# A change to a kernel

A Trainium2 kernel in raw Bass. Each change is traced through the code before it is run; then its result is given, and at the end why.

## The inputs

From the reference program:

~~~python
D_MODEL = 1024
BATCH = 1
SEQ = 256
DEPTH = 1
N_MEM = 256
EPS = 1e-6
S5_WIDTH = D_MODEL // 2
S5_GROUP = 16
S5_GROUPS = S5_WIDTH // S5_GROUP
S5_STATE = 64
DT_MIN = 1e-3
DT_MAX = 1e-1
M_WIDTH = D_MODEL // 2
M_HEADS = 4
M_HEAD_DIM = M_WIDTH // M_HEADS
M_CONV = 4
M_CHUNK = 128
X_HEADS = 4
X_HEAD_DIM = D_MODEL // X_HEADS
D_FF = ((8 * D_MODEL // 3 + 255) // 256) * 256
FFN_CONV = 3
IN_WIDTHS = (S5_WIDTH, M_WIDTH, M_WIDTH, M_WIDTH, M_WIDTH, M_HEADS, M_HEADS, 2 * D_MODEL)
IN_WIDTH = sum(IN_WIDTHS)
DEPTH_2 = 2
Q_BLOCK = 128
LN_EPS = 1e-5
RMS_EPS = 1e-5
N_BUCKETS = 32
MAX_DISTANCE = 2048
N_BIAS_COLS = 16
A_HEADS = 4
A_QK = 64
A_V = 128
B_PAIRS = ((128, 1), (512, 4), (2048, 16))
B_HEADS = 4
B_DIM = 64
C_HEADS = 8
C_KV_GROUPS = 2
C_DIM = 64
CMP_LEN = 32
CMP_STRIDE = 16
CMP_HIDDEN = 256
SLC_BLOCK = 64
SLC_TOP_N = 16
SLC_Q_CHUNK = 32
WIN_SIZE = 512
D_HEADS = 8
D_Q_LORA = 384
D_KV_LORA = 256
D_NOPE = 64
D_ROPE = 32
D_V = 64
ROPE_THETA = 10000.0
CONV_W = 3
def setup_inputs(seed=0):
    out = dict(first_inputs(seed))
    for name, value in second_inputs(seed + 1).items():
        if name != "x":
            out[name + "_2"] = value
    return out
def setup_inputs(seed=0):
    import zlib
    import numpy as np
    out = dict(_drawn_inputs(seed))
    spreads = {}
    factors = {'s5_lam_re': 64.0,
     's5_lam_im': 41.72,
     's5_b_re': 60.504,
     's5_b_im': 59.528,
     's5_c_re': 58.384,
     's5_c_im': 59.496,
     's5_log_dt': 43.184,
     's5_b_glu': 8.0,
     'm_conv_b': 8.0,
     'm_b_i': 8.0,
     'm_norm_g': 4.997,
     'b_gate': 8.0,
     'x_norm_g': 8.0,
     'mem_norm_g': 8.0,
     'f_norm_g': 3.629,
     'f_conv_b': 7.372,
     'ev_lambda_2': 3.395,
     'ev_subln_2': 8.0,
     'od_cmp_pe_2': 8.0,
     'od_q_norm_2': 8.0,
     'od_kv_norm_2': 8.0,
     'ffn_conv_b_2': 8.0}
    for name, (base, spread) in spreads.items():
        noise = np.random.default_rng([zlib.crc32(name.encode()), seed]).standard_normal(out[name].shape)
        drawn = base * np.exp(spread * noise) if base else spread * noise
        out[name] = jnp.asarray(drawn.astype(out[name].dtype))
    for name, factor in factors.items():
        out[name] = (out[name] * factor).astype(out[name].dtype)
    return out
~~~

## The kernel

This version passes the check below. Parts that the changes do not touch are left out, as marked.

~~~python
import math
from contextlib import ExitStack
import concourse.bass as bass
from concourse import mybir
F32 = mybir.dt.float32
F32R = mybir.dt.float32r
BF16 = mybir.dt.bfloat16
I32 = mybir.dt.int32
ACT = mybir.ActivationFunctionType
ALU = mybir.AluOpType
AX = mybir.AxisListType
P = 128
SEQ, D, NT, KD = 256, 1024, 2, 8
# ... lines 14 to 16 left out
FT = FF // P
FI = FT // 2
# ... lines 19 to 24 left out
LAM_INIT = 0.8 - 0.6 * math.exp(0.0)
# ... lines 26 to 42 left out
class Sem:
    def __init__(self, h):
        self.h, self.made, self.seen = h, 0, {}
    def inc(self, n=1):
        self.made += n
        return self.h, n
    def last(self):
        return self.h, self.made
    def at(self, n):
        return self.h, n
    def next(self, who, n=1):
        self.seen[who] = self.seen.get(who, 0) + n
        return self.h, self.seen[who]
# ... lines 56 to 62 left out
class Kernel:
    def __init__(self, nc, ins, out):
        self.nc, self.I, self.out = nc, ins, out
        self.T, self.A, self.V, self.G, self.S = nc.tensor, nc.scalar, nc.vector, nc.gpsimd, nc.sync
# ... lines 67 to 75 left out
        self.s_gb, self.s_lp, self.s_w2 = sem("s_gate_bias_in"), sem("s_lambda_in"), sem("s_w2_in")
# ... lines 77 to 81 left out
        self.s_hi, self.s_lo, self.s_unit = sem("s_w_high"), sem("s_w_low"), sem("s_unit_done")
# ... lines 83 to 88 left out
        self.s_max, self.s_tb, self.s_final, self.s_zero = sem("s_row_max"), sem("s_table"), sem("s_final_norm"), sem("s_zeros")
        self.s_lam, self.s_lexp, self.s_subln = sem("s_lambda"), sem("s_lambda_exp"), sem("s_subln")
# ... lines 91 to 97 left out
    def setup_memory(self):
        nc = self.nc
        self.X = self.sb("X", [P, NT, D])[:, :, :]
# ... lines 101 to 121 left out
    def place(self, at, *dims):
        n = math.prod(dims)
        assert at + n <= self.arena_cols, (at, n)
        return shaped(self.ar[:, at:at + n], dims)
# ... lines 126 to 134 left out
    def a1(self, ins):
        ins.then_inc(*self.s_act.inc())
        self.A.wait_ge(*self.s_act.last())
    def v1(self, ins):
        ins.then_inc(*self.s_dve.inc())
        self.V.wait_ge(*self.s_dve.last())
    def g1(self, ins):
        ins.then_inc(*self.s_pool.inc())
        self.G.wait_ge(*self.s_pool.last())
    def done(self, eng, ins, s):
        ins.then_inc(*s.inc())
        eng.wait_ge(*s.last())
# ... lines 147 to 151 left out
    def filled(self, mm, b, also=(), by=None):
        by = by or self.s_filled[b]
        mm.then_inc(*by.inc())
# ... lines 155 to 172 left out
        A = self.A
# ... lines 174 to 184 left out
        A = self.A
# ... lines 186 to 188 left out
        V = self.V
# ... lines 190 to 215 left out
        A = self.A
# ... lines 217 to 229 left out
        V = self.V
# ... lines 231 to 243 left out
        V = self.V
# ... lines 245 to 250 left out
    def block1_memory(self):
        p = self.place
# ... lines 253 to 275 left out
    def early_units(self):
        I = self.I
# ... lines 278 to 294 left out
    def sync_loads(self):
        S, I = self.S, self.I
        S.dma_start(self.X[:, 0, :], I["x"][0, 0:P]).then_inc(*self.s_x0.inc(16))
        S.dma_start(self.X[:, 1, :], I["x"][0, P:2 * P]).then_inc(*self.s_x1.inc(16))
        S.dma_start(self.cst[:, :], I["cst"]).then_inc(*self.s_cst.inc(16))
# ... lines 300 to 315 left out
        for b, vs in enumerate(VECS):
            r = 0
            for name, k in vs:
                src = flat[name] if name in flat else chunk(I[name][0])
                eng = S if n % 2 else self.A
                eng.dma_start(self.VR[r:r + k, b, :], src).then_inc(*self.s_vec.inc(16))
                r += k
                n += 1
        S.dma_start(self.ld2[0:S5N, :], I["s5_log_dt"][0].rearrange("(n g) -> n g", g=2)).then_inc(*self.s_vec.inc(16))
        self.sync_ring(0)
        S.wait_ge(*self.s_vec.last())
    def sync_block1(self):
        S, I = self.S, self.I
        for u in range(1, 7):
            self.sync_ring(u)
        S.dma_start(self.MEM, I["mem"][0].rearrange("(t p) d -> p t d", p=P)).then_inc(*self.s_mem.inc(16))
# ... lines 332 to 336 left out
    def sync_ring(self, u):
# ... lines 338 to 342 left out
        self.S.dma_start(self.ring_view(u), src).then_inc(*self.s_ring[s].inc(16))
# ... lines 344 to 549 left out
    def act_block1(self):
        A = self.A
# ... lines 552 to 555 left out
        self.act_rms(self.X, self.W1, self.W1scr, self.ss_x, self.s_x1.at(16))
# ... lines 557 to 614 left out
        A = self.A
# ... lines 616 to 634 left out
    def act_mlstm_decay(self):
        A, m = self.A, self.mls
        A.wait_ge(*m["g"].next("A"))
        self.a1(A.activation(self.lse, self.fx, ACT.Abs))
        self.a1(A.activation(self.lse, self.lse, ACT.Exp, scale=-1.0))
        self.done(A, A.activation(self.lse, self.lse, ACT.Ln, bias=1.0), m["lse"])
    def act_mlstm_exp(self):
        A, m = self.A, self.mls
        A.wait_ge(*m["e"].next("A"))
        self.done(A, A.activation(self.E, self.E, ACT.Exp), m["eexp"])
        A.wait_ge(*m["wst"].next("A"))
        self.a1(A.activation(self.iw, self.iw, ACT.Exp))
        self.a1(A.activation(self.em, self.em, ACT.Exp, scale=-1.0))
        self.done(A, A.activation(self.wst, self.wst, ACT.Exp), m["wexp"])
    def act_silu(self, i):
        A, m = self.A, self.mls
# ... lines 651 to 653 left out
        A = self.A
        A.wait_ge(*self.drained(self.s5y_fills[c4]))
        self.done(A, A.activation(self.yS[:, c4, :], self.yS[:, c4, :], ACT.Gelu_apprx_tanh), self.s5sem["y"])
    def dve_block1(self):
        V, ps = self.V, self.ps
        s5 = self.s5sem
        self.done(V, V.memset(self.zb[:, :], 0.0), self.s_zb)
        self.dve_rms(self.X, self.W1, self.ss_x, D, RMS_EPS_1)
# ... lines 662 to 716 left out
    def dve_exp(self, x, out, s=None):
        v, v1 = self.V, self.v1
# ... lines 719 to 723 left out
        v1(v.tensor_scalar(n, n, magic, None, ALU.subtract))
# ... lines 725 to 731 left out
    def dve_s5_prepare(self):
        v, v1 = self.V, self.v1
# ... lines 734 to 742 left out
        v1(v.tensor_scalar(k, k, magic, None, ALU.subtract))
# ... lines 744 to 777 left out
        v1(v.tensor_tensor(ci, ci, t1, ALU.subtract))
# ... lines 779 to 790 left out
    def dve_s5_c(self):
        v, v1, ps = self.V, self.v1, self.ps
# ... lines 793 to 799 left out
        v1(v.tensor_tensor(t0, t0, t1, ALU.subtract))
        v1(v.tensor_tensor(t1, Cr, cib, ALU.mult))
        self.drain(v, v.tensor_tensor(t2, Ci, crb, ALU.mult), self.cn_fill)
        v1(v.scalar_tensor_tensor(t1, t1, -1.0, t2, ALU.mult, ALU.subtract))
        self.Cs = (t0, t1)
    def dve_s5_scan(self, c4):
        v, v1, s5 = self.V, self.v1, self.s5sem
# ... lines 807 to 821 left out
        v1(v.tensor_tensor(zi, zi, t1, ALU.subtract))
# ... lines 823 to 830 left out
        v1(v.tensor_tensor(xr, xr, t1, ALU.subtract))
# ... lines 832 to 852 left out
    def dve_gates_decay(self):
        v, m = self.V, self.mls
        v.wait_ge(*m["lse"].next("V"))
        self.done(v, v.tensor_tensor(self.lf, self.lf, self.lse, ALU.subtract), m["lf"])
    def dve_gates_rows(self):
        v, v1, m, ps = self.V, self.v1, self.mls, self.ps
# ... lines 859 to 863 left out
        v1(v.tensor_tensor(c4(self.a8), self.ig, c4(self.bcum), ALU.subtract))
        self.done(v, v.tensor_tensor(self.dg, bc(self.ident, 1, [P, 8, P]), bc(self.a8, 2, [P, 8, P]), ALU.mult), m["dg"])
    def dve_gates_max(self):
        v, v1, m, ps = self.V, self.v1, self.mls, self.ps
# ... lines 868 to 871 left out
        v1(v.tensor_reduce(amax, AR[:, 0:4, :], AX.X, ALU.max))
        self.drain(v, v.tensor_tensor(E, AR, bc(self.cst[:, C_MASK:C_MASK + P], 1, [P, 8, P]), ALU.add), f)
        v1(v.tensor_reduce(rm, E, AX.X, ALU.max))
# ... lines 875 to 878 left out
        self.done(v, v.tensor_tensor(E, E, bc(rm, 2, [P, 8, P]), ALU.subtract), m["e"])
        v1(v.tensor_tensor(self.iw, mp, rm, ALU.subtract))
        v1(v.tensor_tensor(self.em, self.bcum, rm, ALU.add))
        self.done(v, v.tensor_tensor(self.wst, self.a8[:, 0:4], amax, ALU.subtract), m["wst"])
    def dve_conv_qk(self, i):
        v, v1, qk, qkp = self.V, self.v1, self.qk, self.qkp
# ... lines 885 to 896 left out
        v, v1, m, ps = self.V, self.v1, self.mls, self.ps
# ... lines 898 to 906 left out
    def dve_mlstm_values(self):
        v, v1, m, ps = self.V, self.v1, self.mls, self.ps
# ... lines 909 to 930 left out
        v1(v.tensor_reduce(self.ss_m, self.sq, AX.X, ALU.add))
# ... lines 932 to 934 left out
    def pool_block1(self):
        G, I = self.G, self.I
        for b in self.Bf:
            self.g1(G.memset(b, 0.0))
        for i, name in enumerate(("s5_b_re", "s5_b_im")):
            v = I[name][0].rearrange("(n g) p h -> g p n h", g=2)
            for g in range(2):
                G.dma_start(self.Bf[i][64 * g:64 * g + 64, :, 16 * g:16 * g + 16], v[g]).then_inc(*self.s_s5in.inc(16))
        for i, name in enumerate(("s5_c_re", "s5_c_im")):
            v = I[name][0].rearrange("(c m) h p -> (m h) c p", c=4)
            for g in range(2):
                G.dma_start(self.Cn[i][:, :, g, :], v).then_inc(*self.s_s5in.inc(16))
        G.dma_start(self.gbias[:, 0:4], I["m_b_i"][0].partition_broadcast(P)).then_inc(*self.s_gb.inc(16))
        G.dma_start(self.gbias[:, 4:8], I["m_b_f"][0].partition_broadcast(P)).then_inc(*self.s_gb.inc(16))
        self.done(G, G.memset(self.qkp[:, :, 0:3], 0.0), self.s_pads)
        self.done(G, G.memset(self.va[:, :, :, 128:129], 1.0), self.s_pads)
        self.pool_s5_tables()
    def pool_s5_tables(self):
        g, g1 = self.G, self.g1
        g.wait_ge(*self.s5sem["w"].next("G"))
# ... lines 955 to 957 left out
        for e in range(8):
# ... lines 959 to 963 left out
            g1(g.tensor_tensor(self.Tr[:, :, hi], self.Tr[:, :, hi], tm, ALU.subtract))
# ... lines 965 to 974 left out
            g1(g.tensor_tensor(pr, pr, wi, ALU.subtract))
# ... lines 976 to 991 left out
        self.iw, self.em, self.wst, self.den = self.sm(8), self.sm(8), self.sm(4), self.sm(8)
        self.sync_loads()
        self.pe_block1()
        self.sync_block1()
        self.act_block1()
        self.dve_block1()
        self.pool_block1()
    def late_memory(self):
        self.early.close()
        self.raw = self.sb("raw", [P, RAW, SLOT])
        self.w2p = self.sb("w_parts", [P, 2, 2, SLOT], F32R)
        self.hTr = self.sb("hT_parts", [P, 2, KD, SEQ], F32R)[:, :, :, :]
        self.gTr = self.sb("gT_parts", [P, 2, 2, 2, SEQ], F32R)
        self.arena_cols = 26624
        self.over = {}
        for at in (8192, 14336, 16774):
            with ExitStack() as c:
                c.enter_context(self.nc.sbuf_tensor(f"below{at}", [P, at], F32))
                self.over[at] = c.enter_context(self.nc.sbuf_tensor(f"parts{at}", [P, 2, SLOT], F32R))
        self.ar = self.sb("arena_late", [P, self.arena_cols])
        self.hparts = (self.hTr[:, 0], self.hTr[:, 1])
        self.att_at, self.bt_at = 0, self.arena_cols - NCLS * 256
    def late_units(self):
        I = self.I
        self.lu = lu = []
        def unit(w, c0, k=KD, per=256, split=True):
            lu.append(((k, per), lambda v: [(v, w.rearrange("(k p) n -> p k n", p=P)[:, :, c0:c0 + per])], 1, split))
            return len(lu) - 1
        def ffn(w_up, w_down, first):
            up, down = w_up.rearrange("(k p) n -> p k n", p=P), w_down.rearrange("(k p) n -> p k n", p=P)
            at = {}
            def add(n, i):
                if n == "d":
                    lu.append(((2, D), lambda v: [(v, down[:, 2 * i:2 * i + 2, :])], 1, True))
                else:
                    c0 = 256 * (i + FI * (first if n == "a" else 1 - first))
                    lu.append(((KD, 256), lambda v: [(v, up[:, :, c0:c0 + 256])], 1, True))
                at[n, i] = len(lu) - 1
            add("a", 0)
            add("b", 0)
            add("a", 1)
            for i in range(1, FI):
                add("b", i)
                add("d", i - 1)
                if i < FI - 1:
                    add("a", i + 1)
            add("d", FI - 1)
            return at
        wk = I["od_w_in_2"][0].rearrange("(k p) n -> p k n", p=P)
        self.u_wq = [unit(I["x_wq"][0], c * 256) for c in range(4)]
        self.u_wo = [unit(I["x_wo"][0], c * 256) for c in range(4)]
        self.u_ffn = [ffn(I["f_w_up"][0], I["f_w_down"][0], 0)]
        self.ev_order = [4, 5, 0, 1, 2, 3, *range(6, 15)]
        at = {c: unit(I["ev_w_in_2"][0], c * 256) for c in self.ev_order}
        self.u_ev, self.ev_first = [at[c] for c in range(15)], at[4]
        self.u_evo = [unit(I["ev_w_out_2"][0], c * 256, k=6) for c in range(4)]
        self.u_ffn.append(ffn(I["ffn_w_up_2"][0], I["ffn_w_down_2"][0], 1))
        self.u_od = [unit(I["od_w_in_2"][0], 1280 + c, per=n) for c, n in ((0, 256), (256, 256), (512, 184))]
        self.u_kv = []
        for kv in range(2):
            lu.append(((KD, 256), lambda v, kv=kv: [
                (v[:, :, 64 * j:64 * j + 64], wk[:, :, 512 + 128 * kv + 64 * (j // 2):576 + 128 * kv + 64 * (j // 2)])
                for j in range(4)], 4, True))
            self.u_kv.append(len(lu) - 1)
        self.u_uq = [unit(I["od_w_uq_2"][0], 0, 3, 512, False), unit(I["od_w_uq_2"][0], 512, 3, 256, False)]
        self.u_uk, self.u_uv = unit(I["od_w_uk_2"][0], 0, 2, 512, False), unit(I["od_w_uv_2"][0], 0, 2, 512, False)
        self.u_cmp, self.u_q, self.u_k = [], [], []
        for i in range(4):
            kv, half = divmod(i, 2)
            if i < 2:
                lu.append(((KD, 2, 2, 64), lambda v, u=i: [
                    (v[:, :, m, g, :], wk[:, :, g * 256 + (2 * u + m) * 64:g * 256 + (2 * u + m) * 64 + 64])
                    for m in range(2) for g in range(2)], 4, True))
                self.u_q.append(len(lu) - 1)
            else:
                lu.append(((KD, 256), lambda v, c0=768 + 128 * (i - 2): [
                    (v[:, :, 128 * b:128 * b + 128], wk[:, :, c0 + 256 * b:c0 + 128 + 256 * b]) for b in range(2)], 2, True))
                self.u_k.append(len(lu) - 1)
            w1 = I["od_cmp_w1_2"][0, kv].rearrange("(j p) n -> p j n", p=P)
            lu.append(((8, 256), lambda v, w1=w1, half=half: [(v, w1[:, 8 * half:8 * half + 8, :])], 1, False))
# ... lines 1072 to 1080 stand in the diff
            self.raw_count.append(sums[u % RAW])
            self.split_no.append(n_split)
            if split:
                n_split += 1
                if u not in self.aside:
                    self.slot[u] = len(kept) % 2
                    self.before[u] = kept[-2] if len(kept) >= 2 else None
                    kept.append(u)
    def parts_of(self, u):
        n = math.prod(self.lu[u][0])
        if u in self.aside:
            a = self.over[self.aside[u]]
            return a[:, 0, 0:n], a[:, 1, 0:n]
        s = self.slot[u]
        return self.w2p[:, s, 0, 0:n], self.w2p[:, s, 1, 0:n]
    def raw_view(self, u):
        dims = self.lu[u][0]
        return shaped(self.raw[:, u % RAW, 0:math.prod(dims)], dims)
    def raw_in(self, u):
        return self.s_raw[u % RAW].at(self.raw_count[u])
    def unit_done(self, u):
        return self.s_unit.at(u + 1)
    def sync_unit(self, u):
        S = self.S
        if u >= RAW:
            if self.lu[u - RAW][3]:
                S.wait_ge(*self.s_lo.at(2 * self.split_no[u - RAW] + 2))
            else:
                S.wait_ge(*self.unit_done(u - RAW))
        for dst, src in self.lu[u][1](self.raw_view(u)):
            S.dma_start(dst, src).then_inc(*self.s_raw[u % RAW].inc(16))
    def act_split(self, u):
        if u >= len(self.lu) or not self.lu[u][3]:
            return
        A, (high, _) = self.A, self.parts_of(u)
        h = math.prod(self.lu[u][0]) // 2
        A.wait_ge(*self.raw_in(u))
        if self.before.get(u) is not None:
            A.wait_ge(*self.unit_done(self.before[u]))
        for i in range(2):
            c = slice(i * h, (i + 1) * h)
            self.done(A, A.copy(high[:, c], self.raw[:, u % RAW, c]), self.s_hi)
    def dve_split(self, u):
        if u >= len(self.lu) or not self.lu[u][3]:
            return
        V, s, (high, low) = self.V, self.split_no[u], self.parts_of(u)
        h = math.prod(self.lu[u][0]) // 2
        for i in range(2):
            c = slice(i * h, (i + 1) * h)
            V.wait_ge(*self.s_hi.at(2 * s + i + 1))
            self.done(V, V.tensor_tensor(low[:, c], self.raw[:, u % RAW, c], high[:, c].bitcast(F32), ALU.subtract), self.s_lo)
    def pe_parts(self, u):
        s, dims = self.split_no[u], self.lu[u][0]
        self.T.wait_ge(*self.s_lo.at(2 * s + 2))
        return tuple(shaped(a, dims) for a in self.parts_of(u))
    def pe_ready(self, ready, tiles, kk):
        for t in tiles:
            i = 2 * t + kk // 4
            if ready[i] is not None:
                self.T.wait_ge(*ready[i])
                ready[i] = None
    def pe_late(self, u, kind, xT, n=256, banks=TAIL, ready=None, apart=False):
        T = self.T
        dims, _, _, split = self.lu[u]
        if split:
            wh, wl = self.pe_parts(u)
            if len(dims) == 4:
                wh, wl = (a.rearrange("p k m g c -> p k (m g c)") for a in (wh, wl))
            xh, xl = xT
            pairs = ((wh, xh), (wh, xl), (wl, xh)) if kind == "F" else ((wh, xh), (wl, xh), (wh, xl))
        else:
            T.wait_ge(*self.raw_in(u))
            pairs = ((self.raw_view(u), xT),)
        k = dims[0]
        halves, fills = max(1, math.prod(dims[1:]) // 256), []
        for hh in range(halves):
            b = self.next_bank(banks)
            self.take(b)
            for j in range(2):
                if apart and j:
                    fills.append(self.filled(mm, b))
                    b = self.next_bank(banks)
                    self.take(b)
                o = self.ps[:, b, 0:n] if apart else self.ps[:, b, j * n:(j + 1) * n]
                for kk in range(k):
                    if ready is not None:
                        self.pe_ready(ready, range(NT) if kind == "F" else (j,), kk)
# ... lines 1168 to 1210 left out
        A = self.A
# ... lines 1212 to 1216 left out
    def dve_tile_parts(self, fills):
        V = self.V
        for i, f in enumerate(fills):
            V.wait_ge(*self.s_hhi.next("V"))
            self.drain(V, V.tensor_tensor(self.tile_part(1, i), self.tile_bank(f), self.tile_part(0, i).bitcast(F32), ALU.subtract), f)
    def act_parts(self, fills, free, gain=None):
        A = self.A
# ... lines 1224 to 1234 left out
    def dve_parts(self, fills, gain=None):
        V = self.V
        for i, f in enumerate(fills):
# ... lines 1238 to 1240 left out
            if gain is None:
                self.drain(V, V.tensor_tensor(lo, bank, hi.bitcast(F32), ALU.subtract), f)
            else:
                self.v1(V.scalar_tensor_tensor(lo[:, 0, :], bank[:, 0, :], self.col(gain, 2 * i), hi[:, 0, :].bitcast(F32),
                                               ALU.mult, ALU.subtract))
                self.drain(V, V.scalar_tensor_tensor(lo[:, 1, :], bank[:, 1, :], self.col(gain, 2 * i + 1),
                                                     hi[:, 1, :].bitcast(F32), ALU.mult, ALU.subtract), f)
    def norm_place(self, at, i):
        return self.place(at + 512 * i, 4, P)
# ... lines 1250 to 1253 left out
        A = self.A
# ... lines 1255 to 1270 left out
        V = self.V
# ... lines 1272 to 1286 left out
    def dve_norm_low(self, i, at):
        V = self.V
        V.wait_ge(*self.s_hhi.next("V"))
        self.done(V, V.tensor_tensor(self.tile_part(1, i), self.norm_place(at, i), self.tile_part(0, i).bitcast(F32), ALU.subtract),
# ... lines 1291 to 1299 left out
    def act_layer_norm(self):
        A, X, t = self.A, self.X, 0
        self.act_root(self.mv[:, 0, 1:2])
        A.wait_ge(*self.s_rstd.next("A"))
        self.done(A, A.activation(X[:, t, :], X[:, t, :], ACT.Identity, bias=self.sh[:, 0, 0:1], scale=self.mv[:, t, 1:2]), self.s_xa)
        self.act_root(self.mv[:, 1, 1:2])
    def dve_ln_var(self, t):
        V, mv = self.V, self.mv
# ... lines 1308 to 1310 left out
        V, mv = self.V, self.mv
# ... lines 1312 to 1315 left out
    def dve_ln_tile1(self):
        V, X, mv = self.V, self.X, self.mv
        self.done(V, V.tensor_scalar(X[:, 1, :], X[:, 1, :], mv[:, 1, 0:1], mv[:, 1, 1:2], ALU.subtract, ALU.mult), self.s_xv)
    def pool_rows(self, i, src, n=D):
        self.G.dma_start(self.rowsb[:, i, 0:n], src.partition_broadcast(P)).then_inc(*self.s_rows[i].inc(16))
    def pool_affine(self, parts):
        G, X = self.G, self.X
        for i in range(2):
            G.wait_ge(*self.s_rows[i].last())
        G.wait_ge(*self.s_hlo.at(parts))
        for t in range(NT):
            self.g1(G.tensor_tensor(X[:, t, :], X[:, t, :], self.rowsb[:, 0, :], ALU.mult))
            self.done(G, G.tensor_tensor(X[:, t, :], X[:, t, :], self.rowsb[:, 1, :], ALU.add), self.s_affine)
    def new_ffn(self, l, at):
        self.ff, self.ff_kind, self.ff_base = self.u_ffn[l], 1 if l == 0 else 2, FI * l
        self.y = [[self.place(at + 1024 * p + 512 * j, 2, SEQ) for j in range(2)] for p in range(2)]
        self.g32 = [self.place(at + 2048 + 512 * p, 2, SEQ) for p in range(2)]
# ... lines 1333 to 1335 left out
    def pe_ffn(self, ready):
# ... lines 1337 to 1343 left out
        for i in range(1, FI):
            self.pe_up("b", i)
            self.pe_down(i - 1)
            if i < FI - 1:
                self.pe_up("a", i + 1)
        self.pe_down_last()
    def pe_up(self, n, i, ready=None):
        T, u = self.T, self.ff[n, i]
# ... lines 1352 to 1363 left out
    def pe_down(self, i):
        T = self.T
        wh, wl = self.pe_parts(self.ff["d", i])
# ... lines 1367 to 1374 left out
        mm.then_inc(*self.s_unit.inc())
    def pe_down_last(self):
        T, i = self.T, FI - 1
        wh, wl = self.pe_parts(self.ff["d", i])
# ... lines 1379 to 1388 left out
    def act_ffn(self, cols):
        self.act_split(self.ff["a", 0] + 1)
        self.act_split(self.ff["b", 0] + 1)
        self.act_conv("a", 0, cols)
        self.act_split(self.ff["a", 1] + 1)
        self.act_conv_b(0, cols)
        self.act_gate(0)
        for i in range(1, FI):
            self.act_split(self.ff["b", i] + 1)
            self.act_conv("a", i, cols)
            self.act_split(self.ff["d", i - 1] + 1)
            self.act_conv_b(i, cols)
            if i < FI - 1:
                self.act_gelu(i)
                self.act_split(self.ff["a", i + 1] + 1)
# ... lines 1404 to 1406 left out
        self.act_split(self.ff["d", FI - 1] + 1)
        self.act_ask(ACT.Sqrt)
    def act_conv(self, n, i, cols):
        A, f, y = self.A, self.ff_fills[n, i], self.y[i % 2][n == "b"]
# ... lines 1411 to 1436 left out
    def dve_affine(self, i):
        V, (t, c) = self.V, divmod(i, 4)
        for r in range(2):
            V.wait_ge(*self.s_rows[r].last())
        xs, cs = self.X[:, t, c * 256:(c + 1) * 256], slice(c * 256, (c + 1) * 256)
        self.v1(V.tensor_tensor(xs, xs, self.rowsb[:, 0, cs], ALU.mult))
        self.done(V, V.tensor_tensor(xs, xs, self.rowsb[:, 1, cs], ALU.add), self.s_affine_x)
    def dve_ffn(self, cols):
        self.dve_split(self.ff["a", 0] + 1)
        self.dve_split(self.ff["b", 0] + 1)
        self.dve_conv("a", 0, cols)
        self.dve_split(self.ff["a", 1] + 1)
        self.dve_conv_b(0, cols)
        self.dve_gate(0)
        for i in range(1, FI):
            self.dve_split(self.ff["b", i] + 1)
            self.dve_conv("a", i, cols)
            self.dve_split(self.ff["d", i - 1] + 1)
            self.dve_conv_b(i, cols)
            if i < FI - 1:
                self.dve_split(self.ff["a", i + 1] + 1)
# ... lines 1458 to 1460 left out
        self.dve_split(self.ff["d", FI - 1] + 1)
    def dve_conv(self, n, i, cols):
        V, f, y = self.V, self.ff_fills[n, i], self.y[i % 2][n == "b"]
# ... lines 1464 to 1476 left out
    def dve_gate(self, i):
        V, p = self.V, i % 2
# ... lines 1479 to 1487 left out
        self.done(V, V.tensor_tensor(self.gTr[:, p, 1], g, self.gTr[:, p, 0].bitcast(F32), ALU.subtract), self.s_g)
    def new_attention(self, groups):
        self.att = groups
        self.sc = [self.place(self.att_at + i * 1024, 1024) for i in range(2)]
        self.pt = [self.place(self.att_at + 2048 + i * 1024, 1024) for i in range(2)]
# ... lines 1493 to 1510 left out
    def pe_scores(self, i):
        g, p = self.att[i], i % 2
        self.take(2 * p, 2 * p + 1)
        S = self.scores(i)
# ... lines 1515 to 1558 left out
    def act_exp(self, i):
        A, g, p, b = self.A, self.att[i], i % 2, i % 4
# ... lines 1561 to 1563 left out
        if g["whole"]:
            c0, w = g["segs"][0]
            all_ = slice(c0, c0 + w * len(g["segs"]))
            self.drain(A, A.activation(self.sc[p][:, all_], self.sc[p][:, all_], ACT.Exp), g["s"])
            return
        src, scale = (self.scores(i), g["scale"]) if g["bias"] is None else (self.sc[p], 1.0)
        for j, (c0, w) in enumerate(g["segs"]):
            ins = A.activation(self.sc[p][:, c0:c0 + w], src[:, c0:c0 + w], ACT.Exp, bias=self.nm[b][:, j:j + 1], scale=scale,
# ... lines 1572 to 1597 left out
    def dve_max(self, i):
        V, g, p = self.V, self.att[i], i % 2
# ... lines 1600 to 1609 left out
        ins = V.tensor_reduce(nm, self.by_segment(g, src), AX.X, ALU.max, negate=True)
# ... lines 1611 to 1621 left out
    def dve_sum(self, i):
        V, g = self.V, self.att[i]
        V.wait_ge(*self.drained(g["s"]))
        self.v1(V.tensor_reduce(self.dn[i % 4][:, 0:len(g["segs"])], self.by_segment(g, self.sc[i % 2]), AX.X, ALU.add))
    def dve_out(self, i):
        V, g, p = self.V, self.att[i], i % 2
# ... lines 1628 to 1650 left out
    def bias_memory(self):
        base = self.bt_at
        self.BTl, self.fl = self.place(base, NCLS, 256), self.place(8192, NCLS, 256)
        self.oh, self.tb, self.brow = self.place(base, 4, 384), self.place(base + 1536, 32), self.place(base + 1600, 4, 384)
# ... lines 1655 to 1658 left out
    def sync_bias_table(self):
        S, rb = self.S, self.I["rel_bias_2"]
        S.wait_ge(*self.s_tb.at(1))
        S.dma_start(self.oh[0:33, :, :], self.I["oh"]).then_inc(*self.s_oh.inc(16))
        S.dma_start(self.tb[0:32, 0:8], rb[:, 0:8]).then_inc(*self.s_oh.inc(16))
        S.dma_start(self.tb[0:32, 9:21], rb[:, 4:16]).then_inc(*self.s_oh.inc(16))
# ... lines 1665 to 1676 left out
    def sync_bias_rows(self):
        for c, (c0, w) in enumerate(self.CLS):
            self.S.wait_ge(*self.drained(self.brow_fills[c]))
            self.S.dma_start(self.I["scratch"][c0:c0 + w, :], self.brow[0:w, c, :]).then_inc(*self.s_brow.inc(16))
    def pool_bias_rows(self):
        scr = self.I["scratch"]
        self.G.wait_ge(*self.s_brow.at(64))
        for h in range(NCLS):
            hh, c = divmod(h - 9, 3)
            row = h if h < 9 else 9 + 4 * c + hh
            self.G.dma_start(self.fl[:, h, :], bass.AP(tensor=scr.tensor, offset=row * 384, ap=[[1, P], [1, 256]])).then_inc(
                *self.s_flip.inc(16))
# ... lines 1689 to 1699 left out
        V, c0 = self.V, 512 * self.dve_flips
# ... lines 1701 to 1709 left out
    def dve_add_tile(self, t, f, alpha=None):
        V, xs = self.V, self.X[:, t, 768:1024]
# ... lines 1712 to 1714 left out
        else:
            self.drain(V, V.scalar_tensor_tensor(xs, xs, alpha, self.ps[:, f[0], 0:256], ALU.mult, ALU.add), f)
            self.dve_stats(3, self.X[:, :, 768:1024], (t,))
    def dve_add_half(self, b, alpha=None):
        V, (t, h), f = self.V, divmod(b, 2), self.y_fills[b]
        xs = self.X[:, t, h * 512:(h + 1) * 512]
# ... lines 1721 to 1723 left out
        else:
            self.drain(V, V.scalar_tensor_tensor(xs, xs, alpha, self.ps[:, b, :], ALU.mult, ALU.add), f)
            self.dve_stats(h, self.X[:, :, h * 512:(h + 1) * 512], (t,))
    def act_square(self, t, c, w, f, scr, parts):
        A, xs = self.A, self.X[:, t, c * w:(c + 1) * w]
# ... lines 1729 to 1731 left out
        A = self.A
# ... lines 1733 to 1738 left out
    def dve_sumsq(self, t, parts, ss, eps):
        V = self.V
        V.wait_ge(*self.s_ss.next("V"))
        self.v1(V.tensor_reduce(ss[:, t:t + 1], parts[:, t, :], AX.X, ALU.add))
        self.dve_var(ss[:, t:t + 1], D, eps)
    def dve_rms_tile(self, t, dst, ss, row, s):
        V = self.V
        V.wait_ge(*self.s_std.next("V"))
        self.v1(V.reciprocal(ss[:, t:t + 1], ss[:, t:t + 1]))
        self.done(V, V.scalar_tensor_tensor(dst[:, t, :], self.X[:, t, :], ss[:, t:t + 1], row, ALU.mult, ALU.mult), s)
    def dve_add_chunk(self, c, f, alpha=None):
        V, xs = self.V, self.X[:, :, c * 256:(c + 1) * 256]
# ... lines 1751 to 1756 left out
    def cross_attention(self):
        W, scr = self.place(4096, NT, D), self.place(6144, D)
        qT, y = self.place(4096, 8, SEQ), self.place(6144, NT, D)
        ss1, ss2, ss_f = self.sm(NT), self.sm(NT), self.sm(NT)
        sq = self.sm(NT * 4).rearrange("p (t c) -> p t c", t=NT)
        xrow, frow = self.place(14408, D), self.place(16384, D)
# ... lines 1763 to 1778 left out
        of_last = self.pe_late(self.u_wo[3], "T", self.hparts, apart=True)
        ff = self.pe_tiles(W, [self.s_xn.next("T") for _ in range(NT)], (3, 0, 8, 3, 6))
        self.new_ffn(0, 0)
        self.pe_ffn([self.drained(f) for f in ff])
        S = self.S
        S.wait_ge(*self.full(self.eu_fills[32][-1]))
        for u in range(RAW):
            self.sync_unit(u)
        self.sync_bias_table()
        self.sync_bias_rows()
        for u in range(RAW, len(self.lu)):
            self.sync_unit(u)
        A = self.A
        self.act_ask(ACT.Sqrt)
        A.wait_ge(*self.full(self.eu_fills[34][0]))
        self.act_split(first)
        self.act_squares(x_fills, self.eu_fills[35], scr, sq, ss1)
        self.act_tile_parts(hf, None)
        for u in self.u_wq:
            self.act_split(u + 1)
        self.act_attention()
        self.act_parts(yf, self.unit_done(self.u_wq[-1]))
        for u in self.u_wo:
            self.act_split(u + 1)
        self.act_ask(ACT.Sqrt)
        self.act_squares(of, of_last, scr, sq, ss2)
        self.act_tile_parts(ff, self.unit_done(self.u_wo[-1]))
        def cols(tap, n, m):
            name, r = {0: ("f_conv_w01", 0), 1: ("f_conv_w01", 44), 2: ("f_conv_w2", 0), "b": ("f_conv_b", 0)}[tap]
            return self.col(name, m + FT * (n == "b") + r)
        self.act_ffn(cols)
        for t in range(NT):
            for h in range(2):
                ins = self.act_square(t, h, 512, self.y_fills[2 * t + h], scr, sq)
                if h:
                    self.done(A, ins, self.s_ss)
                else:
                    self.a1(ins)
            self.act_root(ss_f[:, t:t + 1])
        V = self.V
        for c, f in enumerate(x_fills):
            self.dve_add_chunk(c, f)
        self.dve_bias_table()
        self.dve_split(first)
        V.wait_ge(*self.s_xrow.at(16))
        for t in range(NT):
            self.dve_add_tile(t, self.eu_fills[35][t])
            self.dve_sumsq(t, sq, ss1, RMS_EPS_1)
            self.dve_rms_tile(t, W, ss1, xrow, self.s_xn)
        self.dve_tile_parts(hf)
        self.dve_bias_rows()
        for c, u in enumerate(self.u_wq):
            self.dve_split(u + 1)
            self.dve_evac(qf[c], qT[:, 2 * c:2 * c + 2, :])
        self.dve_attention(flips=True)
        self.dve_flip()
        self.dve_parts(yf)
        for c, u in enumerate(self.u_wo):
            self.dve_split(u + 1)
            if c < 3:
                self.dve_add_chunk(c, of[c])
        V.wait_ge(*self.s_frow.at(16))
        for t in range(NT):
            self.dve_add_tile(t, of_last[t])
            self.dve_sumsq(t, sq, ss2, RMS_EPS_1)
            self.dve_rms_tile(t, W, ss2, frow, self.s_xn)
        self.dve_tile_parts(ff)
        self.dve_ffn(cols)
        V.wait_ge(*self.s_rows[0].at(16))
        sq2 = sq[:, :, 0:2]
        for b in range(4):
            self.dve_add_half(b)
            if b == 1:
                self.dve_sumsq(0, sq2, ss_f, RMS_EPS_1)
            if b == 2:
                self.dve_rms_tile(0, self.X, ss_f, self.rowsb[:, 0, :], self.s_final)
        self.dve_sumsq(1, sq2, ss_f, RMS_EPS_1)
        self.dve_rms_tile(1, self.X, ss_f, self.rowsb[:, 0, :], self.s_final)
        G = self.G
        G.wait_ge(*self.full(self.i_fills[1]))
# ... lines 1859 to 1864 stand in the diff
        def out(ps, ri, f):
            o = y[:, t, hp * 512:hp * 512 + 512].rearrange("p (h d) -> p h d", h=2)
            self.drain(self.V, self.V.tensor_tensor(o, ps.rearrange("p (h d) -> p h d", h=2), bc(ri, 2, [P, 2, 256]), ALU.mult), f)
        h0 = 2 * hp
        return self.group(
            1 / 16, None,
            [(j * 256, 256, [qT[:, 2 * (h0 + j) + k, t * P:(t + 1) * P] for k in range(2)],
              [self.kX[:, 2 * (h0 + j) + k, :] for k in range(2)]) for j in range(2)],
            [(0, 256), (256, 256)], [(b * P, P) for b in range(4)],
            [(j * 256, 256, [(2 * j + kt, self.vX[:, kt, (h0 + j) * 256:(h0 + j + 1) * 256]) for kt in range(2)]) for j in range(2)], out)
    def even_layer(self):
        p = self.place
        qa, ka, va = p(4096, 8, SEQ), p(6144, 4, SEQ), p(7168, NT, 512)
        B = [[p(8192 + i * 2048, 4, SEQ), p(9216 + i * 2048, 2, SEQ), p(9728 + i * 2048, 2, SEQ)] for i in range(3)]
        y, sq = p(14336, NT, 768), p(17408, 8, P)
        self.ev_tmp, lp = p(18944, 512).rearrange("p (h d) -> p h d", h=4), p(18432, 4, 64)
        self.lam, l2, ss = self.sm(1), self.sm(2), self.sm(8)
        self.lr = [self.sm(4) for _ in range(2)]
        groups = []
        for t in range(NT):
            for mp in range(2):
                groups.append(self.causal(
                    t, [mp * 4 + h for h in range(4)], lambda m: [qa[:, m, :]], lambda m: [ka[:, m // 2, :]],
                    (0, 4, self.BTl[:, 0:4, :]), 0.125, lambda m, kt: va[:, kt, (m % 4) * P:(m % 4 + 1) * P], P,
                    self.diff_out(t, mp, y)))
        for t in range(NT):
            step = 2 if t == 0 else 1
            for h0 in range(0, 4, step):
                groups.append(self.dilated_group(t, list(range(h0, h0 + step)), B, y))
        self.new_attention(groups)
        self.new_stats(4)
        heads = lambda tt: y[:, tt, 0:512].rearrange("p (h d) -> p h d", h=4)
        apart = lambda a: a.rearrange("p (m g) t -> p g m t", g=2)
        T = self.T
        hf = self.pe_tiles(self.X, [self.s_final.at(t + 1) for t in range(NT)], (7, 12, 5, 1, 3))
        ready = [self.drained(f) for f in hf]
        pf = {c: self.pe_late(self.u_ev[c], "T" if c in (4, 5, 8, 11, 14) else "F", self.hparts, ready=ready)[0] for c in self.ev_order}
        self.pe_wait_drained([pf[12], pf[14]])
        self.pe_attention()
        T.wait_ge(*self.s_subln.at(2))
        yf = self.pe_transposes(y, kt=6, banks=(4, 5))
        self.pe_wait_drained(yf[-1:])
        of = [self.pe_late(u, "T", self.hparts)[0] for u in self.u_evo[0:3]]
# ... lines 1908 to 1917 stand in the diff
                self.act_evac(pf[c], B[(c - 6) // 3][(c - 6) % 3])
        self.act_attention()
        self.act_ask(ACT.Sqrt)
        self.act_root(ss)
        self.act_parts(yf, self.unit_done(self.u_ev[-1]))
        for u in self.u_evo:
# ... lines 1924 to 1939 stand in the diff
                self.dve_evac(pf[c], va[:, :, (c - 4) * 256:(c - 3) * 256])
            elif c >= 6 and (c - 6) % 3 == 0:
                self.dve_evac_halves(pf[c], apart(B[(c - 6) // 3][0]))
        self.dve_attention()
        for tt in range(NT):
            self.v1(V.tensor_tensor(sq[:, 4 * tt:4 * tt + 4, :], heads(tt), heads(tt), ALU.mult))
        self.v1(V.tensor_reduce(ss, sq, AX.X, ALU.add))
        self.dve_root(ss, P, RMS_EPS_2)
        self.v1(V.reciprocal(ss, ss))
        self.v1(V.tensor_scalar(ss, ss, 1.0 - LAM_INIT, None, ALU.mult))
        for tt in range(NT):
            self.v1(V.tensor_tensor(heads(tt), heads(tt), bc(ss[:, 4 * tt:4 * tt + 4], 2, [P, 4, P]), ALU.mult))
        V.wait_ge(*self.s_rows[0].at(32))
        gain = bc(self.rowsb[:, 0, 0:P], 1, [P, 4, P])
        for tt in range(NT):
            self.done(V, V.tensor_tensor(heads(tt), heads(tt), gain, ALU.mult), self.s_subln)
        self.dve_parts(yf)
        for c, u in enumerate(self.u_evo):
            self.dve_split(u + 1)
            if c < 3:
                self.dve_add_chunk(c, of[c], ALPHA)
        G = self.G
        G.wait_ge(*self.s_final.at(2))
# ... lines 1963 to 1969 stand in the diff
    def diff_out(self, t, mp, y):
        def out(ps, ri, f):
            V = self.V
            yv, pv = y[:, t, 0:512].rearrange("p (h d) -> p h d", h=4), ps.rearrange("p (h d) -> p h d", h=4)
            if mp == 0:
                self.drain(V, V.tensor_tensor(yv, pv, bc(ri, 2, [P, 4, P]), ALU.mult), f)
                return
            self.v1(V.tensor_scalar(self.lr[t], ri, self.lam[:, 0:1], None, ALU.mult))
            self.drain(V, V.tensor_tensor(self.ev_tmp, pv, bc(self.lr[t], 2, [P, 4, P]), ALU.mult), f)
            self.v1(V.tensor_tensor(yv, yv, self.ev_tmp, ALU.subtract))
        return out
    def dilated_group(self, t, hh, B, y):
        keys, nk, n = (t + 1) * P, t + 1, len(hh)
        def bias(S, sc):
            f = lambda a: a[:, 0:3 * n * keys].rearrange("p (h k) -> p h k", h=3 * n)
            return [(f(sc), f(S), self.BTl[:, 9 + 3 * hh[0]:9 + 3 * hh[0] + 3 * n, 128 * (1 - t):256])]
        def out(ps, ri, f):
            o = y[:, t, 512 + 64 * hh[0]:512 + 64 * (hh[0] + n)].rearrange("p (h d) -> p h d", h=n)
            self.drain(self.V, self.V.tensor_tensor(o, ps[:, 0:64 * n].rearrange("p (h d) -> p h d", h=n), bc(ri, 2, [P, n, 64]), ALU.mult), f)
        return self.group(
            0.125, bias,
            [((3 * j + i) * keys, keys, [B[i][0][:, h, t * P:(t + 1) * P]], [B[i][1][:, h // 2, 0:keys]])
             for j, h in enumerate(hh) for i in range(3)],
            [(3 * keys * j, 3 * keys) for j in range(n)], [(b * P, P) for b in range(3 * nk * n)],
            [(64 * j, 64, [((3 * j + i) * nk + kt, B[i][2][:, kt, h * 64:h * 64 + 64]) for i in range(3) for kt in range(nk)])
             for j, h in enumerate(hh)], out)
    def layer_tail(self, l, before, of_last):
        at = 3072
        rows = (self.I["ln_g_2"], self.I["ln_b_2"])
        V = self.V
        for i in range(2):
            self.pool_rows(i, rows[i][l, 0])
        self.act_layer_norm()
        for t in range(NT):
            self.dve_add_tile(t, of_last[t], ALPHA)
            self.dve_ln_var(t)
            self.dve_ln_rstd(t)
        self.dve_ln_tile1()
        hf = self.pe_tiles(self.X, (self.s_xa.next("T"), self.s_xv.next("T")), (3, 2, 6, 3, 10))
        self.new_ffn(1 + l, 0)
        self.pe_ffn(self.norm_ready(8 * l))
        self.act_norm_parts(hf, 2 * l, at, self.unit_done(before))
        self.dve_norm_parts(hf, 2 * l, at)
        def cols(tap, n, m):
            return self.col("ffn_conv_b_2", m + l * FT) if tap == "b" else self.col(f"ffn_conv_w_2{l}", m + tap * FT)
        self.act_ffn(cols)
        self.dve_ffn(cols)
        self.new_stats(2)
        self.G.wait_ge(*self.s_affine_x.at(8 * l + 8))
        for i in range(2):
            self.pool_rows(i, rows[i][l, 1])
        if l == 1:
            self.last_norm()
            return
        self.act_layer_norm()
        for b in range(4):
            self.dve_add_half(b, ALPHA)
            if b == 1:
                self.dve_ln_var(0)
            if b == 2:
                self.dve_ln_rstd(0)
        self.dve_ln_var(1)
        self.dve_ln_rstd(1)
        self.dve_ln_tile1()
    def odd_layer(self):
        at = [4096]
        def take(*dims):
            a = self.place(at[0], *dims)
            at[0] += math.prod(dims)
            assert at[0] <= self.bt_at
            return a
        qT, kT, vv = take(2, 4, SEQ), take(2, SEQ), take(NT, 2, P)
        self.Gt = Gt = take(NT, 696)
        self.tmp8 = self.place(at[0], 8, 64)
        cqT, ckT = take(3, SEQ), take(2, SEQ)
        uq, qf, kf, vm = take(NT, 768), take(NT, 8, P), take(NT, 8, P), take(NT, 512)
        KS, XS = self.place(0, 4, SEQ), self.place(1024, 2, 16, 2, NCMP)
        cqn, ckn, scr = self.place(1984, NT, 384), self.place(2752, NT, 256), self.place(3264, 384)
        self.rt, self.kr = [self.place(3648 + 128 * i, 8, 16) for i in range(2)], self.place(3904, 32)
        hid, kc, vc = take(2, 2, 30), take(2 * NCMP), take(2, 64)
        w2 = self.place(self.bt_at - 512, 2, 2, 128)
# ... lines 2051 to 2058 left out
        hf = self.pe_tiles(self.X, (self.s_xa.next("T"), self.s_xv.next("T")), (7, 12, 4, 1, 3))
        ready = self.norm_ready(4)
        gf = [self.pe_late(u, "T", self.hparts, n=n, ready=ready)[0] for u, n in zip(self.u_od, (256, 256, 184))]
# ... lines 2062 to 2102 left out
        A = self.A
        self.act_norm_parts(hf, 1, 0, self.unit_done(self.u_ffn[1]["b", FI - 1]))
        for u, f, c, n in zip(self.u_od, gf, (0, 256, 512), (256, 256, 184)):
# ... lines 2106 to 2131 left out
        V = self.V
        self.dve_norm_parts(hf, 1, 0)
        for u in self.u_od:
# ... lines 2135 to 2137 left out
        V.wait_ge(*self.s_zero.at(2))
# ... lines 2139 to 2181 left out
        G = self.G
        self.g1(G.memset(qT, 0.0))
        self.g1(G.memset(qf[:, :, :, 96:128], 0.0))
        self.done(G, G.memset(kf[:, :, :, 96:128], 0.0), self.s_zero)
        self.pool_affine(8)
        G.wait_ge(*self.unit_done(self.u_od[0]))
        for kv in range(2):
            for d in range(2):
                src = self.I["od_cmp_w2_2"][0, kv].rearrange("(k p) n -> p k n", p=P)
                G.dma_start(w2[:, kv, :, 64 * d:64 * d + 64], src).then_inc(*self.s_w2.inc(16))
        self.layer_tail(1, self.u_odo[-1], of_last)
    def pe_compress(self, kv, half, XS):
# ... lines 2194 to 2203 left out
        if half == 0:
            mm.then_inc(*self.s_unit.inc())
# ... lines 2206 to 2212 left out
        V, bank = self.V, self.bank2(f)
# ... lines 2214 to 2222 left out
    def dve_rotate(self, tt, uq, qf, kf):
        V, v1, rt, kr, Gt = self.V, self.v1, self.rt, self.kr, self.Gt
# ... lines 2225 to 2232 left out
        v1(V.tensor_tensor(qf[:, tt, :, 64:80], rt[0], rt[1], ALU.subtract))
# ... lines 2234 to 2240 left out
        v1(V.tensor_tensor(kr[:, 0:16], ra, rb, ALU.subtract))
# ... lines 2242 to 2297 left out
    def last_norm(self):
        V, A, X, mv = self.V, self.A, self.X, self.mv
# ... lines 2300 to 2312 left out
    def dve_last(self, t, c, root):
        V, xs, mv = self.V, self.X[:, t, c], self.mv
        self.v1(V.scalar_tensor_tensor(xs, xs, mv[:, t, 0:1], self.rowsb[:, 0, c], ALU.subtract, ALU.mult))
# ... lines 2316 to 2319 left out
    def store(self):
        S, X = self.S, self.X
        for i, (t, c) in enumerate(((0, slice(0, D)), (1, slice(0, D // 2)), (1, slice(D // 2, D)))):
            S.wait_ge(*self.s_ready.at(i + 1))
            S.dma_start(self.out[0, t * P:(t + 1) * P, c], X[:, t, c]).then_inc(*self.s_out.inc(16))
# ... lines 2325 to 2335 left out
_INS = ['x', 'mem', 'mix_norm_g', 'w_in', 's5_lam_re', 's5_lam_im', 's5_b_re', 's5_b_im', 's5_c_re', 's5_c_im',
# ... lines 2337 to 2339 left out
        'ev_lambda_2', 'ev_subln_2', 'od_w_in_2', 'od_w_out_2', 'od_cmp_pe_2', 'od_cmp_w1_2', 'od_cmp_w2_2',
# ... lines 2341 to 2382 left out
~~~

## The check

Each version is built for the chip and then run in the instruction-level simulator with its race detector on. The run must end, and the outputs must be finite and agree with the reference within bounds. A version can fail by a data race, a semaphore race, a deadlock, NaN or inf, wrong values, a read of memory that it has not written, or a refusal by the build. The simulator fills memory that was never written with NaN and refuses most reads of bytes that still belong to an earlier tile.

## Change 1, to the kernel above

~~~diff
--- before.py
+++ after.py
@@ -1072,9 +1072,10 @@
             self.u_cmp.append(len(lu) - 1)
         self.u_odo = [unit(I["od_w_out_2"][0], c * 256) for c in range(4)]
         self.u_ffn.append(ffn(I["ffn_w_up_2"][1], I["ffn_w_down_2"][1], 1))
-        self.aside = {self.u_ffn[0]["a", 0]: 8192, self.u_ffn[1]["a", 0]: 8192, self.u_ffn[2]["a", 0]: 8192,
+        first_up, last_down = self.u_ffn[0]["a", 0], self.u_ffn[0]["d", FI - 1]
+        self.aside = {first_up: 8192, last_down: 8192, self.u_ffn[1]["a", 0]: 8192, self.u_ffn[2]["a", 0]: 8192,
                       self.ev_first: 14336, self.u_od[0]: 16774}
-        self.split_no, self.slot, self.before, self.raw_count = [], {}, {}, []
+        self.split_no, self.slot, self.before, self.raw_count = [], {}, {last_down: first_up}, []
         sums, n_split, kept = [0] * RAW, 0, []
         for u, (_, _, n, split) in enumerate(lu):
             sums[u % RAW] += 16 * n
@@ -1859,6 +1860,7 @@
         G.dma_start(xrow, self.I["x_norm_g"][0].partition_broadcast(P)).then_inc(*self.s_xrow.inc(16))
         self.pool_bias_rows()
         G.dma_start(frow, self.I["f_norm_g"][0].partition_broadcast(P)).then_inc(*self.s_frow.inc(16))
+        G.dma_start(self.place(18432, 4, 64), self.I["ev_lambda_2"][0].partition_broadcast(P)).then_inc(*self.s_lp.inc(16))
         self.G.wait_ge(*self.full(self.att[-1]["s"]))
         self.pool_rows(0, self.I["final_norm_g"])
     def cross_group(self, t, hp, qT, y):
@@ -1908,10 +1910,11 @@
         of_last = self.pe_late(self.u_evo[3], "T", self.hparts, apart=True)
         A = self.A
         self.act_tile_parts(hf, self.unit_done(self.u_ffn[0]["b", FI - 1]))
-        A.wait_ge(*self.s_lam.next("A"))
-        self.done(A, A.activation(l2, l2, ACT.Exp), self.s_lexp)
         for c in self.ev_order:
             self.act_split(self.u_ev[c] + 1)
+            if c == 9:
+                A.wait_ge(*self.s_lam.next("A"))
+                self.done(A, A.activation(l2, l2, ACT.Exp), self.s_lexp)
             if c in (2, 3):
                 self.act_evac(pf[c], ka[:, 2 * (c - 2):2 * (c - 2) + 2, :])
             elif c >= 6 and (c - 6) % 3:
@@ -1924,16 +1927,19 @@
             self.act_split(u + 1)
         V = self.V
         self.dve_tile_parts(hf)
-        V.wait_ge(*self.s_zero.at(1))
-        V.wait_ge(*self.s_lp.at(16))
-        self.v1(V.tensor_tensor(lp[:, 0, :], lp[:, 0, :], lp[:, 1, :], ALU.mult))
-        self.v1(V.tensor_tensor(lp[:, 2, :], lp[:, 2, :], lp[:, 3, :], ALU.mult))
-        self.done(V, V.tensor_reduce(l2, lp[:, 0:4:2, :], AX.X, ALU.add), self.s_lam)
-        V.wait_ge(*self.s_lexp.next("V"))
-        self.v1(V.tensor_tensor(self.lam, l2[:, 0:1], l2[:, 1:2], ALU.subtract))
-        self.v1(V.tensor_scalar(self.lam, self.lam, LAM_INIT, None, ALU.add))
         for c in self.ev_order:
             self.dve_split(self.u_ev[c] + 1)
+            if c == 0:
+                V.wait_ge(*self.s_zero.at(1))
+            if c == 7:
+                V.wait_ge(*self.s_lp.at(16))
+                self.v1(V.tensor_tensor(lp[:, 0, :], lp[:, 0, :], lp[:, 1, :], ALU.mult))
+                self.v1(V.tensor_tensor(lp[:, 2, :], lp[:, 2, :], lp[:, 3, :], ALU.mult))
+                self.done(V, V.tensor_reduce(l2, lp[:, 0:4:2, :], AX.X, ALU.add), self.s_lam)
+            if c == 12:
+                V.wait_ge(*self.s_lexp.next("V"))
+                self.v1(V.tensor_tensor(self.lam, l2[:, 0:1], l2[:, 1:2], ALU.subtract))
+                self.v1(V.tensor_scalar(self.lam, self.lam, LAM_INIT, None, ALU.add))
             if c < 2:
                 self.dve_evac_halves(pf[c], apart(qa[:, 4 * c:4 * c + 4, :]))
             elif c in (4, 5):
@@ -1963,7 +1969,6 @@
         for a in [qa, B[0][0], B[1][0]]:
             self.g1(G.memset(a, 0.0))
         self.done(G, G.memset(B[2][0], 0.0), self.s_zero)
-        G.dma_start(lp, self.I["ev_lambda_2"][0].partition_broadcast(P)).then_inc(*self.s_lp.inc(16))
         self.pool_rows(0, self.I["ev_subln_2"][0], n=P)
         G.wait_ge(*self.s_subln.at(2))
         self.layer_tail(0, self.u_evo[-1], of_last)
~~~

### Trace

1. Diff by hunk, no judgement.
   - `late_units`: `last_down` (`u_ffn[0]["d", FI - 1]`) joins `aside` at column 8192. `before` starts as `{last_down: first_up}`. It touches `over[8192]`, the `w2p` slots, and `slot`/`before` of later units.
   - Cross-attention Pool code: the lambda DMA now goes to columns 18432.. after `frow`, on `s_lp`.
   - Even layer, ACT: the Exp of `l2` moves into trip `c == 9`.
   - Even layer, DVE: the `s_zero` wait moves to `c == 0`, the lambda products to `c == 7`, and `lam` to `c == 12`.
   - Even layer, Pool: the old lambda DMA is removed.

2. Size and legality of the aside. `over[at]` is `[P, 2, SLOT]`. The largest unit printed is `KD*256 = 2048` elements, and `last_down` is `(2, D)`, also 2048. With SLOT 2048 (its definition is left out) `over[8192]` covers 8192..12287. `parts_of` returns `a[:, 0, 0:n]` as F32R, as for `first_up`, so the matmul operands keep their kind.

3. Does the loop overwrite the preset `before[last_down]`? The assignments sit under `if u not in self.aside`, so the preset survives. The loop leaves other asides out of `before`, and `.get(u)` gives None for them as it did.

4. Is `first_up` finished before `last_down` overwrites it? With FI 11, `act_split(self.ff["d", 9] + 1)` in trip i = 10 splits `last_down`. It waits `raw_in`, then `unit_done(first_up)`, which is `s_unit.at(first_up + 1)`. PE raises `s_unit` unit by unit. The low half on DVE waits `s_hi.at(2 * s + i + 1)`, which ACT gives only after that wait. `first_up` was used many trips earlier, so the wait cannot stall PE either.

5. Who else holds 8192..12287 during the first FFN? `new_ffn(0, 0)` takes `y` at 0..2047 and `g32` at 2048..3071. `W` is 4096..6143, `scr` is 6144..7167, `frow` is 16384..17407. `fl` starts at 8192, but `dve_flip` precedes `dve_parts(yf)` and the whole FFN on DVE. ACT splits `last_down` only after convolution work that depends on PE output, which in turn depends on DVE's `s_xn` and `dve_tile_parts(ff)`. The flips are therefore ordered before it.

6. Who writes there next? The even layer puts `B[0]` at 8192..10239 and `B[1]` at 10240..12287. Pool zeroes `B[0][0]` and `B[1][0]` after `s_final.at(2)`. DVE's second `s_final` follows `dve_add_half(3)`, which consumes the last `y_fills`. Those accumulate `pe_down_last`, the sole PE reader of `last_down`, so both halves are read by then. ACT's evacuations into `B[0][1]` and others follow PE fills made from `X` after `s_final`. The hazard is closed.

7. Slots after the exclusion. The ends of `kept` are b10, d9; `last_down` and `ev_first` are skipped. ev5 gets `before` = b10, ev0 gets d9, ev1 gets ev5, ev2 gets ev0. Slot parity is `len(kept) % 2`, so the unit two back is always the slot's previous holder. `split_no` counts asides too, so `s_hi`/`s_lo` thresholds do not move. `raw_count` is untouched. No new stall: ev1's split needs ev5 done, and ev5's split was issued two trips earlier.

8. Lambda DMA: are columns 18432..18687 free? `over[14336]` ends at 18431, `sq` covers 17408..18431, `ev_tmp` starts at 18944, `bt_at` is 26624 − 21·256 = 21248. `over[16774]` is split at the end of layer 0's FFN, long after `lam`. In cross-attention the printed places stop at `frow`'s 17407; lines 1763 to 1778 are left out.

9. Could those bytes still be early-arena data, given `self.early.close()`? Pool first runs `pool_bias_rows`, with `self.G.wait_ge(*self.s_brow.at(64))`. These rows come from DVE work after `dve_tile_parts(hf)`, which follows the drain of `eu_fills[35]`, ACT's squares and roots, and PE's tiles. All early engine work precedes that through waits, so the new DMA is ordered behind it.

10. DMA to DVE. The Trainium skill's DMA page says data is known to have landed only once the full 16 has arrived. `V.wait_ge(*self.s_lp.at(16))` stands before the first product, and `s_lp` has a single increment now as before. The source expression is unchanged. DVE's in-place products chain through `v1` waits.

11. Does the ACT/DVE handshake lock? The order is 4, 5, 0, 1, 2, 3, 6..14. DVE at c = 7 first splits ev8, then raises `s_lam` to 1. That needs ACT's split of ev8, made in ACT's c = 7 before its own evacuation. ACT at c = 9 first splits ev10, then waits for `s_lam`. Its earlier `pf[8]` evacuation needs PE on ev8, whose `s_lo` DVE gave before the products. DVE at c = 12 splits ev13, which needs ACT's trip 12, then waits for `s_lexp`; ACT raised that at c = 9. No backward edge appears.

12. Removed early waits. `s_zero` used to precede everything. Trips 4 and 5 now run without it and in the arena write only `va` (7168..8191), which no memset touches. The `qa` halves are written at c = 0 and 1, after the wait; `B[i][0]` at c = 6, 9, 12, later still. The memsets ahead of the one counted are closed by `g1`, so `s_zero` at 1 covers all four. Does `va` overwrite live data? The `pf[4]` fill already depends on `s_final` through PE's tiles.

13. `lam` is first read in `diff_out` under `dve_attention`, after the loop, so c = 12 is in time. `l2` is written at c = 7, exponentiated at c = 9 behind `s_lam`, read at c = 12 behind `s_lexp`. `s_lam.next("A")` and `s_lexp.next("V")` both give 1, as before.

14. Weighing. No fault emerged. The riskiest new access is the write of `last_down` over `first_up` at 8192; `A.wait_ge(*self.unit_done(self.before[u]))` closes it, and `s_final.at(2)` closes the following memset. Residual risk lies in the lines left out around 1763 and the early layout. The forecast is a pass.

Verdict before the run: it passes the check (chance of passing: 89 in 100).

### Result

The version passed the check.

## Why change 1 passed

A near version failed with a data race:

~~~text
RaceCondition: Single-core race (core 0)
WRITE(parts8192) without proper synchronization with prior op WRITE(arena_late) which is Pool instruction #140, but this WRITE is only synchronized with Pool instructions through #133.
Prior Instruction I-12201 :  PL Memset wait:S[s_pool_step]>=90 out=[dt.float32@arena_late_set+11472:[[26624, 128], [128, 16], [1, 32]]] mode=Const constant=0  update:S[s_pool_step]++1
Current Instruction I-10028 : DVE TensorTensor wait:S[s_w_high]>=186 out=[dt.float32r@parts8192_set+3072:[[4096, 128], [1, 1024]]] in=[dt.float32@raw_set+5120:[[6144, 128], [1, 1024]], dt.float32@parts8192_set+1024:[[4096, 128], [1, 1024]]] op=AluOpType.subtract  update:S[s_w_low]++1
~~~

From that version to this one:

~~~diff
--- before.py
+++ after.py
@@ -1073,8 +1073,8 @@
         self.u_odo = [unit(I["od_w_out_2"][0], c * 256) for c in range(4)]
         self.u_ffn.append(ffn(I["ffn_w_up_2"][1], I["ffn_w_down_2"][1], 1))
-        self.aside = {self.ev_first: 14336, self.u_od[0]: 16774}
-        for ff in self.u_ffn:
-            self.aside[ff["a", 0]] = self.aside[ff["d", FI - 1]] = 8192
-        self.split_no, self.slot, self.before, self.raw_count = [], {}, {}, []
+        first_up, last_down = self.u_ffn[0]["a", 0], self.u_ffn[0]["d", FI - 1]
+        self.aside = {first_up: 8192, last_down: 8192, self.u_ffn[1]["a", 0]: 8192, self.u_ffn[2]["a", 0]: 8192,
+                      self.ev_first: 14336, self.u_od[0]: 16774}
+        self.split_no, self.slot, self.before, self.raw_count = [], {}, {last_down: first_up}, []
         sums, n_split, kept = [0] * RAW, 0, []
         for u, (_, _, n, split) in enumerate(lu):
@@ -1084,7 +1084,4 @@
             if split:
                 n_split += 1
-                for ff in self.u_ffn:
-                    if u == ff["d", FI - 1]:
-                        self.before[u] = ff["a", 0]
                 if u not in self.aside:
                     self.slot[u] = len(kept) % 2
~~~

The riskiest access is the split of `last_down` into `over[8192]`, columns 8192..12287 of the late arena. `act_split` waits for `unit_done(self.before[u])`, that is, until PE has finished with `first_up`. The next printed writers there, the memsets of `B[0][0]` and `B[1][0]`, follow `G.wait_ge(*self.s_final.at(2))`, after the FFN sums are consumed.

The near version put the last down unit of every FFN aside. Its DVE write waits `S[s_w_high]>=186`, so its split number is 92: 8 + 33 + 15 + 4 units precede the second FFN, whose 33 units are 60..92. It is that FFN's last down unit, writing the second half of the low part. The prior Pool memset at 11472 is `qf[:, :, :, 96:128]` of `odd_layer`, since `qf` starts at 11376. Pool reaches it after `layer_tail(0, ...)`, whose last printed gate before it is `s_affine_x.at(8)`, not the end of that FFN. The message says that the DVE write is synchronized with Pool only through #133, so nothing ordered it against #140.

Here `aside` lists `last_down` for `u_ffn[0]` only; the second FFN's last down unit stays in `w2p`. The deciding rule, that overlapping writes by two engines need a wait between them, comes from the message. The chip was not run.

The trace in hindsight. The forecast was right. Steps 4 and 6 decided it: `unit_done(first_up)` guards the write over the first unit, and `s_final.at(2)` guards the memsets that follow. The trace did not ask why only the first FFN's last down unit moves, which is what the near version shows. Step 2 rested on a SLOT of 2048; the message's row of 4096 for two parts confirms it. Step 6 rested on left-out lines for `y_fills`, and step 8 on the unseen lines 1763 to 1778. The pass settles these doubts for the simulator only.

To carry over. When weights are parked in a shared arena for several layers, check for each layer separately which engine writes those columns next and what wait holds that write until the last read. A queue such as Pool may already be at the next layer's memsets.
